# A change to a kernel

A Trainium2 kernel in raw Bass. Each change is traced through the code before it is run; then its result is given, and at the end why.

## The inputs

From the reference program:

~~~python
D_MODEL = 1024
BATCH = 1
SEQ = 512
DEPTH = 2
DEC_BATCH = 8
DEC_SEQ = 1
PAST_LEN = 1024
PAGE_SIZE = 128
HEAD_DIM = 64
N_FOX_HEADS = 8
N_RET_HEADS = 8
FOX_WIDTH = N_FOX_HEADS * HEAD_DIM
RET_WIDTH = N_RET_HEADS * HEAD_DIM
EVEN_IN = 3 * FOX_WIDTH + N_FOX_HEADS + 4 * RET_WIDTH
CONV_WIDTH = 3
D_FF = 2816
Q_BLOCK = 128
RET_CHUNK = 128
RET_ANGLE_BASE = 10000.0
N_EVEN = (DEPTH + 1) // 2
N_ODD = DEPTH // 2
N_MOD = 9
DEEPNORM_ALPHA = (2.0 * DEPTH) ** 0.25
DEEPNORM_BETA = (8.0 * DEPTH) ** -0.25
LN_EPS = 1e-5
GN_EPS = 1e-6
kernel_name = "fox_retnet_shortconv_macaron_deepnorm_adaln_step"
_drawn_inputs = setup_inputs
def setup_inputs(seed: int = 0) -> dict:
    key = jax.random.key(seed)
    k = jax.random.split(key, 24)
    def nrm(kk, shape, scale):
        return jax.random.normal(kk, shape, jnp.float32) * scale
    n_pages = PAST_LEN // PAGE_SIZE
    used = DEC_BATCH * n_pages
    n_phys = used + max(1, used // 4)
    page_table = jax.random.permutation(k[0], n_phys)[:used].reshape(DEC_BATCH, n_pages).astype(jnp.int32)
    d = D_MODEL
    return {
        "x_prompt": nrm(k[1], (BATCH, SEQ, d), 1.0),
        "x_sample": nrm(k[2], (DEC_BATCH, DEC_SEQ, d), 1.0),
        "cache_k": nrm(k[3], (N_EVEN, n_phys, PAGE_SIZE, N_FOX_HEADS, HEAD_DIM), 1.0),
        "cache_v": nrm(k[4], (N_EVEN, n_phys, PAGE_SIZE, N_FOX_HEADS, HEAD_DIM), 1.0),
        "cache_logf": jax.nn.log_sigmoid(3.0 + nrm(k[5], (N_EVEN, n_phys, PAGE_SIZE, N_FOX_HEADS), 1.0)),
        "state_ret": nrm(k[6], (N_EVEN, DEC_BATCH, N_RET_HEADS, HEAD_DIM, HEAD_DIM), 0.5),
        "state_conv": nrm(k[7], (N_ODD, DEC_BATCH, CONV_WIDTH - 1, d), 1.0),
        "page_table": page_table,
        "c_prompt": nrm(k[8], (BATCH, d), 1.0),
        "c_sample": nrm(k[9], (DEC_BATCH, d), 1.0),
        "w_ada": nrm(k[10], (DEPTH, d, N_MOD * d), 0.5 * d ** -0.5),
        "b_ada": nrm(k[11], (DEPTH, N_MOD * d), 0.01),
        "w_ffn_in": nrm(k[12], (DEPTH, 2, d, 2 * D_FF), d ** -0.5),
        "w_ffn_out": nrm(k[13], (DEPTH, 2, D_FF, d), DEEPNORM_BETA * D_FF ** -0.5),
        "ln_g": 1.0 + nrm(k[14], (DEPTH, 3, d), 0.01),
        "ln_b": nrm(k[15], (DEPTH, 3, d), 0.01),
        "w_in_even": nrm(k[16], (N_EVEN, d, EVEN_IN), d ** -0.5),
        "b_forget": 3.0 + nrm(k[17], (N_EVEN, N_FOX_HEADS), 0.5),
        "w_out_even": nrm(k[18], (N_EVEN, d, d), DEEPNORM_BETA * d ** -0.5),
        "w_in_odd": nrm(k[19], (N_ODD, d, 3 * d), d ** -0.5),
        "conv_w": nrm(k[20], (N_ODD, CONV_WIDTH, d), CONV_WIDTH ** -0.5),
        "w_out_odd": nrm(k[21], (N_ODD, d, d), DEEPNORM_BETA * d ** -0.5),
    }
def setup_inputs(seed=0):
    import zlib
    import numpy as np
    out = dict(_drawn_inputs(seed))
    spreads = {}
    factors = {'cache_k': 3.452, 'cache_logf': 23.76}
    for name, (base, spread) in spreads.items():
        noise = np.random.default_rng([zlib.crc32(name.encode()), seed]).standard_normal(out[name].shape)
        drawn = base * np.exp(spread * noise) if base else spread * noise
        out[name] = __import__('jax').numpy.asarray(drawn.astype(out[name].dtype))
    for name, factor in factors.items():
        out[name] = (out[name] * factor).astype(out[name].dtype)
    return out
~~~

## The kernel

This version passes the check below. Parts that the changes do not touch are left out, as marked.

~~~python
import concourse.bass as bass
from concourse import mybir
from contextlib import ExitStack
import numpy as np
D = 1024
KT = D // 128
SEQ = 512
NS = 8
HP, HS = SEQ // 2, NS // 2
HT = HP + HS
NTOK = SEQ + NS
DFF = 2816
FT = DFF // 128
FH = FT // 2
NSUB = 6
MT = 3 * KT
# ... lines 17 to 27 left out
LAG = 4
CENTRE = 1
MODULATE_AT = 6
NADA = 8
ADA_W = 256
# ... lines 33 to 38 stand in the diff
EVEN, ODD = 1, 4
CH_IN = {0: 2 * FT, 1: 28, 2: 2 * FT, 3: 2 * FT, 4: 24, 5: 2 * FT}
CH_OUT = {0: 2 * KT, 1: KT, 2: 2 * KT, 3: 2 * KT, 4: KT, 5: 2 * KT}
# ... lines 42 to 48 stand in the diff
    return ([(m, g) for m in ADAS[n] for g in range(GATE_GROUP)]
            + [(m, g) for m in ADAS[n] for g in range(GATE_GROUP, GROUPS)])
def turned_before(m, part):
    n = max(i for i in range(m) if m in ADAS[i])
    return groups_before(n) + ada_order(n).index((m, (GATE_GROUP if part == 0 else GROUPS) - 1)) + 1
def pieces_at(n):
    places = {0: (), 1: ((5, END), (5,)) * KT, 2: ((4, 8, END), (4, 8)) * KT}[len(ADAS[n])]
    slots = [(s, t) for s, ts in enumerate(places) for t in ts]
    at = {}
# ... lines 58 to 62 left out
def host_tables():
    p = np.arange(128)
    f = np.float32
    ident = np.eye(128, dtype=f)
# ... lines 67 to 90 left out
    four_parts = np.zeros((128, 9), f)
    for r in range(9):
        four_parts[r::32, r] = 1
    res = np.concatenate([ident, ones, ones / D, p[:, None].astype(f), gdec, tail.reshape(128, 32),
# ... lines 95 to 113 left out
def build_step(nc, a, out, last=NSUB):
# ... lines 115 to 122 left out
    with ctx:
        top = [(nc.sbuf_base + 31) // 32 * 32]
        def region(size):
            at = top[0]
# ... lines 127 to 129 left out
        def put(name, shape, dt, at):
            return nc.alloc_sbuf_tensor_at(name, shape, dt, offset=at)
# ... lines 132 to 139 left out
        R_H = region(2 * 4 * KT * NTOK)
        h_hi = put("h_hi", [128, KT, 2, HT], F32R, R_H)
        h_lo = put("h_lo", [128, KT, 2, HT], F32R, R_H + 4 * KT * NTOK)
        R_HID = region(2 * 4 * FT * NTOK)
# ... lines 144 to 148 left out
        R_ADA = region(4 * 4096)
        ada_w = put("ada_w", [128, NADA, KT // 2, ADA_W], F32, R_H)
        ada_sums = put("ada_sums", [128, 2, ADA_W], F32, R_ADA + 3 * 4096)
        R_TMP = region(5 * 4 * NTOK)
# ... lines 153 to 164 stand in the diff
        silu_a = put("silu_a", [128, 2, 2, HT], F32, R_TMP)
        gated = put("gated", [128, 2, 2, HT], F32, R_TMP + 8 * NTOK)
        tile_sum = put("tile_sum", [128, 2, HT], F32, R_TMP)
        mean = put("mean", [128, 2, HT], F32, R_TMP)
        shift = put("shift", [128, 2, HT], F32, R_TMP + 4 * NTOK)
# ... lines 170 to 172 left out
        res = new("res", [128, 1710])
        ident, ones, mean_w = res[:, 0:128], res[:, 128:256], res[:, 256:384]
# ... lines 175 to 180 left out
        four_parts = res[:, 1701:1710]
        unit = res[:, 1637:1701].rearrange("p (b c) -> p b c", b=8)
        own_head = res[:, 421:485].rearrange("p (h c) -> p h c", h=8)[:, :, 0:1]
        params = new("params", [128, 4 * 128])
        c_t = new("c_t", [128, KT, 9])
        c_act = new("c_act", [128, KT, 32])
        mod = new("mod", [128, 3, MT, 9])
        root_try = new("root_try", [128, 1])
        mod_b = new("mod_b", [128, KT, 9])
        samp8 = new("samp8", [128, 8])
        samp_t = new("samp_t", [128, KT, 8])
        eps_ln = new("eps_ln", [128, 1])
        LN_G, LN_B, CONV_W, C_AT = 144, 192, 256, 280
# ... lines 194 to 259 left out
        ps = ctx.enter_context(nc.psum_tensor("ps", [128, 8, 512], F32))
        def pair(q):
            return ps[:, 2 * q:2 * q + 2, 0:HT]
        consts_in = sem("consts_in")
        rows_in = sem("rows_in")
        x_rows_in = sem("x_rows_in")
        eps_ready = sem("eps_ready")
        params_t = sem("params_t")
        params_ready = sem("params_ready")
        c_ready = sem("c_ready")
        cond_ready = sem("cond_ready")
        x_t = sem("x_t")
        x_copied = sem("x_copied")
# ... lines 273 to 279 left out
        ada_used = sem("ada_used")
        mod_steps = sem("mod_steps")
# ... lines 282 to 297 left out
        first_full = [sem(f"first_full{k}") for k in range(6)]
# ... lines 299 to 307 left out
        rows_made = sem("rows_made")
        rows_copied = sem("rows_copied")
        c_blank = sem("c_blank")
        ada_turned = sem("ada_turned")
# ... lines 312 to 336 left out
        def is_first(i):
            return isinstance(i, int) and i == 0
        def turned_at(n, g):
            second = n in (2, 5)
            if g < GATE_GROUP:
                return (7, ADA_W + 72 + g * 18) if second else (6, g * 18)
            return (6, 144 + (g - GATE_GROUP) * 18) if second else (7, ADA_W + (g - GATE_GROUP) * 18)
# ... lines 344 to 355 left out
        ffn_in = {n: w_view(a["w_ffn_in"][n // 3, (n % 3) // 2]) for n in FFN}
# ... lines 357 to 362 left out
        def first_view(n, k):
            if n in FFN:
                return ffn_in[n][:, :, k * DFF:k * DFF + 128]
# ... lines 366 to 373 stand in the diff
                centre_tile(eng, t, part)
        def centre_tile(eng, t, part):
            eng.tensor_tensor(x[:, t], x[:, t], mean[:, :, :], ALU.subtract).then_inc(centred[part], 1)
# ... lines 377 to 386 stand in the diff
                                   ).then_inc(samp_mod, 1)
                pool.wait_ge(samp_mod, KT * n + t + 1)
                pool.tensor_tensor(h32[:, t, :, HP:HT], two(samp_t[:, t]), two(mod[:, m, t, 1:9]), ALU.add
# ... lines 390 to 393 left out
        def _(sp):
            def chunk(c, k, src, kt):
                if not (isinstance(c, int) and c < 2):
                    sp.wait_ge(chunk_cut, c - 1)
                sp.dma_start(raw[:, k, 0:kt, :], src).then_inc(raw_full[k], 16)
# ... lines 399 to 401 left out
            def first_chunk(n):
                if n < last:
                    chunk(chunks_before(n), 0, first_view(n, 0), KT)
            def piece(n, q):
# ... lines 406 to 412 stand in the diff
            def even_loads(chunk):
                c0 = chunks_before(EVEN)
# ... lines 415 to 428 left out
                sp.dma_start(page_row[:, :], a["page_table"].rearrange("b g -> (b g)").unsqueeze(0)).then_inc(ev("ids_in"), 16)
# ... lines 430 to 480 left out
                sp.wait_ge(ev("ret_state_ready"), 2)
# ... lines 482 to 488 stand in the diff
                     (1, 64, a["ln_b"].rearrange("l s (r c) -> (l s r) c", c=128)),
                     (2, 0, a["conv_w"].rearrange("o j (r c) -> (o j r) c", c=128)),
                     (2, 24, a["c_prompt"].rearrange("b (r c) -> (b r) c", c=128)),
                     (2, 32, a["c_sample"].rearrange("b (r c) -> (b r) c", c=128)),
# ... lines 493 to 520 stand in the diff
                        if s == 2 * KT - 4:
                            early_chunk(n)
                        chunk(chunks_before(n, True) + s, k, ffn_out[n][:, k * FH:(k + 1) * FH, m * 128:(m + 1) * 128], FH)
                        if s >= 2:
                            ahead = min(total, NADA // 2 * (s - 1) if s < 4 else NADA + (0, 3, 5)[len(ADAS[n])] * (s - 3) // 2)
# ... lines 526 to 534 left out
                else:
                    def body(i):
                        for j in range(2):
                            for k in range(3):
                                q = 3 * j + k
                                chunk(chunks_before(n) + i * 6 + q, q % 2,
                                      odd_in[:, :, bass.ds(i * 256 + (j * 128 + k * D), 128)], KT)
                    for q in range(2, 6):
                        at = q // 3 * 128 + q % 3 * D
# ... lines 544 to 548 left out
                def body(i):
                    for k in range(2):
                        chunk(chunks_before(n, True) + i * 2 + k, k, mixer_out[n][:, :, bass.ds((i * 2 + k) * 128, 128)], KT)
# ... lines 552 to 571 left out
                sp.wait_ge(ev("tails_stored"), 32)
# ... lines 573 to 578 stand in the diff
                pool.memset(later[:, :, NPG - 1:NPG], 0.0).then_inc(ev("later_ready"), 1)
                for g in range(NPG - 2, -1, -1):
                    pool.wait_ge(ev("later_ready"), NPG - 1 - g)
                    pool.tensor_tensor(later[:, :, g:g + 1], later[:, :, g + 1:g + 2], past[:, :, g + 1:g + 2], ALU.add
# ... lines 583 to 587 left out
            pool.memset(c_act[:, :, :], 0.0).then_inc(c_blank, 1)
            pool.memset(eps_ln[:, :], LN_EPS / ALPHA ** 2).then_inc(eps_ready, 1)
            pool.memset(eps_gn[:, :], GN_EPS).then_inc(eps_ready, 1)
# ... lines 591 to 602 left out
                    def body(i):
                        for k in range(2):
                            cut(chunks_before(n, second) + i * 2 + k, k, kt)
# ... lines 606 to 633 left out
        def _(pe):
            def product(c, k, q, kt, hi, lo, kt0=0, start=True, stop=True, between=None):
                pe.wait_ge(chunk_cut, c + 1)
                for t in range(kt):
                    if between:
                        between(t)
                    for step, (w, v) in enumerate(((w_hi, hi), (w_hi, lo), (w_lo, hi))):
                        for half in range(2):
                            mm = pe.matmul(ps[:, 2 * q + half, 0:HT], w[:, k, t, :], v[:, kt0 + t, half, :],
                                           start=start and t == 0 and step == 0,
# ... lines 644 to 650 stand in the diff
                bank, at = turned_at(m, g)
                for u in range(2):
                    mm = pe.matmul(ps[:, bank, at + u * 9:at + u * 9 + 9], ada_sums[:, i % 2, u * 128:(u + 1) * 128], four_parts,
                                   start=True, stop=True)
                mm.then_inc(ada_turned, 1)
            def piece(n, q, bank):
                if q % 2 == 0:
                    pe.wait_ge(ada_full[q // 2 % (NADA // 2)], (2 * groups_before(n) + q) // NADA * 32 + 32)
                for t in range(KT // 2):
                    at = q % 2 * (KT // 2) + t
                    mm = pe.matmul(ps[32 * t:32 * t + 32, bank, 0:ADA_W], c_act[:, at, :], ada_w[:, q % NADA, t, :],
                                   start=at < KT // 2, stop=at >= KT // 2)
                mm.then_inc(ada_used, 1)
# ... lines 664 to 674 left out
            def first_products(n, q0, q1):
# ... lines 676 to 683 stand in the diff
                            pe.wait_ge(h_lo_done, KT * n + t + 1)
                        hi, lo = (second_hi, second_lo) if k else (w_hi[:, 0], w_lo[:, 0])
                        for step, (w, v) in enumerate(((hi, h_hi), (hi, h_lo), (lo, h_hi))):
                            for half in range(2):
                                mm = pe.matmul(ps[:, 2 * q + half, 0:HT], w[:, t, :], v[:, t, half, :],
# ... lines 689 to 719 stand in the diff
                    pe.wait_ge(x_copied, t - 1)
                for j in range(4):
                    mm = pe.transpose(ps[:, 2 + t % 2, j * 128:(j + 1) * 128], x_rows[:, j, t * 128:(t + 1) * 128], ident)
                mm.then_inc(x_t, 1)
# ... lines 724 to 733 stand in the diff
                    mm = pe.matmul(ps[:, 4 + half, 0:HT], mean_w, tile_sum[:, half, :], start=True, stop=True)
                mm.then_inc(half_summed, 1)
            def norm_sums(n):
                after = range(GROUPS * len(ADAS[n]) - AFTER, GROUPS * len(ADAS[n])) if ADAS[n] else ()
# ... lines 738 to 758 left out
            def even_pe():
                c0 = chunks_before(EVEN)
                def body(i):
# ... lines 762 to 767 stand in the diff
                pe.wait_ge(ev("pool_in"), 32)
# ... lines 769 to 976 left out
                def body(i):
                    for j in range(2):
                        for k in range(3):
                            if is_first(i) and j == 0 and k < 2:
                                continue
                            m, q = i * 2 + j, 3 * j + k
                            if k == 0 and not is_first(i):
                                pe.wait_ge(ev("conv_steps"), m * 12 - 13)
                            if k == 1 and not (is_first(i) and j == 0):
                                pe.wait_ge(ev("cg_copied"), m)
                            if k == 2 and not (is_first(i) and j == 0):
                                pe.wait_ge(ev("conv_steps"), m * 12 - 9)
                            product(c0 + i * 6 + q, q % 2, ((1, 3)[j], 0, 2)[k], KT, h_hi, h_lo)
# ... lines 990 to 992 left out
            def tails():
                pe.wait_ge(ev("conv_steps"), 12 * KT + 1)
                pe.transpose(ps[:, 7, 0:128], tail_s[:, :, :, :].rearrange("p b j t -> p (b j t)"), ident)
                pe.transpose(ps[0:2 * KT, 7, 128:256], tail_p[:, :, :].rearrange("p j t -> p (j t)"), ident).then_inc(ev("tails_t"), 1)
# ... lines 997 to 1003 left out
            for n in range(last):
                if n in FFN:
                    f0 = FT * ffns_before(n)
                    def body(i):
                        for j in range(2):
                            for k in range(2):
                                if is_first(i) and j == 0:
# ... lines 1011 to 1022 stand in the diff
                    now = pieces_at(n)
                    def between(s, t):
                        if s == 0 and (0, t) in now and 0 in now[0, t]:
                            pe.wait_ge(gate_done, f0 + FT)
                        pieces(n, now.get((s, t), ()))
                    def body(i):
                        for j in range(2):
                            for k in range(2):
                                s = i * 4 + 2 * j + k
                                if k == 0 and not (n == 0 and is_first(i)):
                                    pe.wait_ge(drained, 2 * (KT * n + i * 2 + j - 1))
                                if s == 1:
                                    pe.wait_ge(hid_lo_done, f0 + FT)
                                product(chunks_before(n, True) + s, k, j, FH, hid_hi, hid_lo,
                                        kt0=k * FH, start=k == 0, stop=k == 1, between=lambda t: between(s, t))
                                if (i, j, k) == (EARLY // 2, 0, 0):
                                    shift_sums(n)
                                between(s, END)
                                last_turn(n, s)
                    second_product(n, body)
                else:
                    if n == EVEN:
                        even_pe()
                        hi, lo = h_hi, h_lo
                    else:
                        odd_pe()
                        hi, lo = mix_hi, mix_lo
                    def body(i):
                        for k in range(2):
                            pe.wait_ge(drained, 2 * (KT * n + i * 2 + k - 1))
                            product(chunks_before(n, True) + i * 2 + k, k, k, KT, hi, lo,
                                    between=mixed_ready if n == ODD and (i, k) == (0, 0) else None)
                            if (i, k) == (EARLY // 2, 0):
                                shift_sums(n)
                            if n == ODD and (i, k) == (0, 0):
                                tails()
# ... lines 1059 to 1075 left out
        def _(act):
# ... lines 1077 to 1080 left out
            def norm_act(n):
                act.wait_ge(mean_done, n + 1)
                act.activation(mean[:, :, :], pair(2), ACT.Identity).then_inc(mean_ready, 1)
# ... lines 1084 to 1088 left out
                act.wait_ge(eps_ready, 2)
                act.activation(dev, dev, ACT.Sqrt, bias=eps_ln[:, :]).then_inc(dev_done, 1)
                for i in after_groups(n)[1:]:
                    group_sums(n, i)
# ... lines 1093 to 1099 stand in the diff
                               bias=params[:, LN_B + n * KT + t:LN_B + n * KT + t + 1]).then_inc(ln_done, 1)
            def affine(n):
# ... lines 1102 to 1104 left out
                for t in range(KT):
                    if n + 1 == last:
                        act.wait_ge(normed, KT * n + t + 1)
# ... lines 1108 to 1119 stand in the diff
                    act.wait_ge(h32_samp, KT * n + t + 1)
                    act.activation(h_hi[:, t], h32[:, t], ACT.Identity).then_inc(h_hi_done, 1)
            def cut(n, c, k, kt, chunks=1):
# ... lines 1123 to 1125 left out
                act.activation(w_hi[:, k, 0:kt, :], raw[:, k, 0:kt, :], ACT.Identity).then_inc(hi_cut, chunks)
            def early_cut(n):
                if n + 1 < last:
                    act.wait_ge(early_full, 16 * (n + 1))
                    act.activation(early_hi[:, :, :], early_raw[:, :, :], ACT.Identity).then_inc(early_hi_cut, 1)
            def even_act():
                c0 = chunks_before(EVEN)
                def body(i, more=True):
                    for k in range(2):
                        m = i * 2 + k
                        if more:
                            cut(EVEN, c0 + m + 2, k, KT)
                        else:
                            act.wait_ge(chunk_used, c0 + m + 1)
                        tile = proj[:, bass.ds(m, 1)].rearrange("p a c -> p (a c)")
                        act.activation(tile[:, 0:SEQ].rearrange("p (h c) -> p h c", h=2), ps[:, 2 * k:2 * k + 2, 0:HP],
                                       ACT.Identity).then_inc(ev("copied"), 1)
                        act.activation(tile[:, SEQ:NTOK].rearrange("p (h c) -> p h c", h=2), ps[:, 2 * k:2 * k + 2, HP:HT],
                                       ACT.Identity).then_inc(ev("copied"), 1)
# ... lines 1145 to 1240 left out
                act.activation(hn_dev[:, :].rearrange("p (h c) -> p h c", h=2), ps[0:NH, 0:2, 0:HT], ACT.Sqrt,
                               bias=eps_gn[0:NH, :]).then_inc(ev("hn_dev_done"), 1)
# ... lines 1243 to 1280 left out
            def second_product(n):
# ... lines 1282 to 1285 left out
                def body(i):
                    for u in range(2 * per_tile):
# ... lines 1288 to 1305 left out
                        if i >= EARLY // 2 and tile_ends:
                            t = i * 2 + u // per_tile
                            if t == EARLY:
                                act.wait_ge(half_summed, n + 1)
                                act.activation(shift[:, :, :], pair(2), ACT.Identity, scale=KT / EARLY).then_inc(shift_ready, 1)
                            if t == KT - 1:
                                act.activation(root_try[:, :], eps_ln[:, :], ACT.Sqrt)
                            squares(n, SQUARES_WITH[t])
                act.wait_ge(chunk_used, c0)
                if n == EVEN:
# ... lines 1316 to 1329 stand in the diff
                               ACT.Identity).then_inc(x_copied, 1)
# ... lines 1331 to 1345 stand in the diff
                if n in FFN:
                    f0 = FT * ffns_before(n)
                    def body(i, final):
                        for j in range(2):
                            c = chunks_before(n) + i * 4 + 2 * j
                            kt = next_tiles(n, False) if final and j else KT
                            cut(n, c + 2, 0, kt)
                            if not (n == 0 and is_first(i)):
                                act.wait_ge(gate_done, f0 + i * 2 + j - 1)
                            act.activation(silu_a[:, j], pair(2 * j), ACT.Silu).then_inc(silu_done, 1)
# ... lines 1356 to 1361 stand in the diff
                    with act.Fori(1, FT // 2 - 1) as i:
                        body(i, False)
                    body(FT // 2 - 1, True)
# ... lines 1365 to 1371 left out
            for j in range(4):
                for g in range(2):
                    act.wait_ge(y_t, 2 * j + g + 1)
                    act.activation(y_rows[:, j, g * 512:(g + 1) * 512], ps[:, 2 + g, :], ACT.Identity).then_inc(y_copied, 1)
            act.wait_ge(y_t, 9)
            act.activation(ys_rows[:, :].rearrange("p (g c) -> p g c", g=2), ps[0:NS, 4:6, :], ACT.Identity).then_inc(y_copied, 1)
        @block.vector
# ... lines 1379 to 1409 stand in the diff
                dve.tensor_scalar(v, v, (0.5 if n in FFN else 1.0) / ALPHA, None, ALU.mult).then_inc(mod_steps, 1)
            def modulate(n):
                for t in range(KT):
                    if n:
# ... lines 1414 to 1419 stand in the diff
                            + (t if t < CENTRE else t - CENTRE) + 1)
                dve.tensor_tensor(x[:, t], x[:, t], pair(2), ALU.mult).then_inc(normed, 1)
            def low(n, t):
                dve.wait_ge(h_hi_done, KT * n + t + 1)
                dve.tensor_tensor(h_lo[:, t], h32[:, t], h_hi[:, t].bitcast(F32), ALU.subtract).then_inc(h_lo_done, 1)
            def residual(n, i, j, q):
# ... lines 1426 to 1430 left out
                dve.scalar_tensor_tensor(xt[:, :, 0:HP], ps[:, 2 * q:2 * q + 2, 0:HP], g[:, 0:1], xt[:, :, 0:HP],
                                         ALU.mult, ALU.add).then_inc(drained, 1)
# ... lines 1433 to 1435 left out
                dve.tensor_tensor(xt[:, :, HP:HT], xt[:, :, HP:HT], samp8[:, :].rearrange("p (h c) -> p h c", h=2),
                                  ALU.add).then_inc(samp_added, 1)
                s0 = (KT - 1) * n + t
# ... lines 1439 to 1461 left out
                def body(i):
                    for j in range(2):
                        product_done(i, j)
                        residual(n, i, j, j)
# ... lines 1466 to 1502 left out
            def chain(instruction):
# ... lines 1504 to 1509 stand in the diff
                chain(dve.tensor_copy(page_f[:, :], page_ids[:, :]))
# ... lines 1511 to 1514 left out
                dve.tensor_tensor(lf_a[:, 0:4, :], ps[:, 7, 0:4 * NH].rearrange("p (j h) -> p j h", j=4),
                                  b_fg[:, :].unsqueeze(1).to_broadcast([128, 4, NH]), ALU.add).then_inc(ev("fg_z"), 1)
                dve.tensor_tensor(lf_a[0:NS, 4, :], ps[0:NS, 7, 4 * NH:5 * NH], b_fg[0:NS, :], ALU.add).then_inc(ev("fg_z"), 1)
# ... lines 1518 to 1526 left out
                dve.tensor_tensor(sm["col"][0:NS, :].rearrange("p (b h) -> p b h", b=NS),
                                  logf[0:NS, 4:5, :].to_broadcast([NS, NS, NH]), delta, ALU.mult).then_inc(ev("lfnd_ready"), 1)
# ... lines 1529 to 1684 left out
            def odd_dve():
# ... lines 1686 to 1690 left out
                def body(i):
                    for j in range(2):
                        m = i * 2 + j
                        s0 = m * 12 + 1
# ... lines 1695 to 1710 left out
                        dve.scalar_tensor_tensor(z_s[:, :], old[1], w[1], z_s[:, :], ALU.mult, ALU.add).then_inc(steps, 1)
                        dve.wait_ge(steps, s0 + 7)
                        dve.scalar_tensor_tensor(z_s[:, :], old[0], w[0], z_s[:, :], ALU.mult, ALU.add).then_inc(steps, 1)
                        dve.wait_ge(steps, s0 + 8)
# ... lines 1715 to 1726 left out
            dve.wait_ge(params_t, 1)
            for k, r in ((0, 128), (1, 112), (2, 96), (3, 128)):
# ... lines 1729 to 1735 stand in the diff
                if n in FFN:
                    f0 = FT * ffns_before(n)
                    def body(i):
                        for j in range(2):
                            dve.wait_ge(chunk_used, chunks_before(n) + i * 4 + 2 * j + 2)
                            dve.wait_ge(silu_done, f0 + i * 2 + j + 1)
                            if not (n == 0 and is_first(i)):
                                dve.wait_ge(hid_hi_done, f0 + i * 2 + j - 1)
                            dve.tensor_tensor(gated[:, j], silu_a[:, j], pair(2 * j + 1), ALU.mult).then_inc(gate_done, 1)
                            dve.wait_ge(hid_hi_done, f0 + i * 2 + j + 1)
                            m = bass.ds(i * 2 + j, 1)
                            dve.tensor_tensor(hid_lo[:, m].rearrange("p a h c -> p (a h) c"), gated[:, j],
                                              hid_hi[:, m].rearrange("p a h c -> p (a h) c").bitcast(F32),
                                              ALU.subtract).then_inc(hid_lo_done, 1)
                    loop(dve, n == 0, FT // 2, body)
                    residuals(n, lambda i, j: dve.wait_ge(chunk_used, chunks_before(n, True) + i * 4 + 2 * j + 2))
                else:
                    (even_dve if n == EVEN else odd_dve)()
                    residuals(n, lambda i, j: dve.wait_ge(chunk_used, chunks_before(n, True) + i * 2 + j + 1))
# ... lines 1755 to 1785 left out
~~~

## The check

Each version is built for the chip and then run in the instruction-level simulator with its race detector on. The run must end, and the outputs must be finite and agree with the reference within bounds. A version can fail by a data race, a semaphore race, a deadlock, NaN or inf, wrong values, a read of memory that it has not written, or a refusal by the build. The simulator fills memory that was never written with NaN and refuses most reads of bytes that still belong to an earlier tile. The race detector takes semaphore waits and drains, with what follows from them, as order. Queue order serves between TensorE's matmuls and transposes, except in the row-tile case below; on another engine it does not order a compute instruction's write after an earlier compute instruction's read, whatever the distance. It also counts as data races, when nothing orders them, two engines on one PSUM bank and 32-partition quadrant, reads included; two matmuls from different row tiles of one tiling mode into one bank and quadrant; and two Pool instructions in which different Q7 cores both read or both write the same 16 partitions, the cores being counted from each operand's start partition. A wait on an engine's compute instruction covers its earlier compute instructions. Most reads of SBUF or PSUM bytes last written under another tensor's name are refused, padding included.

## Change 1, to the kernel above

~~~diff
--- before.py
+++ after.py
@@ -33,6 +33,7 @@
 GROUPS = MT * 128 // ADA_W
 GATE_GROUP = 2 * D // ADA_W
 AFTER = GROUPS - GATE_GROUP
+FIRST_LAG = 3
 ADAS = {0: (1, 2), 1: (), 2: (3,), 3: (4, 5), 4: (), 5: ()}
 END = FH
 FFN = (0, 2, 3, 5)
@@ -42,7 +43,7 @@
 def chunks_before(n, second=False):
     return sum(CH_IN[i] + CH_OUT[i] for i in range(n)) + (CH_IN[n] if second else 0)
 def mod_steps_before(n):
-    return 4 + 7 * (n - 1) if n else 0
+    return 7 * n
 def groups_before(n):
     return sum(GROUPS * len(ADAS[i]) for i in range(n))
 def ada_order(n):
@@ -153,12 +154,13 @@
         early_raw = put("early_raw", [128, KT, 128], F32, R_ADA)
         early_hi = put("early_hi", [128, KT, 128], F32R, R_ADA + 4096)
         early_lo = put("early_lo", [128, KT, 128], F32R, R_ADA + 8192)
-        ada_rows = put("ada_rows", [9, 4, 512], F32, R_TMP)
+        first_sums = put("first_sums", [128, GATE_GROUP, ADA_W], F32, R_TMP)
+        gate_sums = put("gate_sums", [128, 2, ADA_W], F32, R_TMP + 16 * NTOK)
         x_rows = put("x_rows", [128, 4, D], F32, R_H)
         p_rows = put("p_rows", [128, 4, 128], F32, R_H + 16384)
         s_rows = put("s_rows", [NS, D], F32, R_H + 16384 + 2048)
-        ada_first = put("ada_first", [128, 4, KT, 512], F32, R_HID + 4 * KT * NTOK)
-        ada_fifth = put("ada_fifth", [128, KT, 512], F32, R_ADA)
+        ada_first = put("ada_first", [128, GATE_GROUP, KT, ADA_W], F32, R_HID + 4 * KT * NTOK)
+        ada_gate = put("ada_gate", [128, 2, KT, ADA_W], F32, R_ADA)
         h32 = put("h32", [128, KT, 2, HT], F32, R_HID)
         y_rows = put("y_rows", [128, 4, D], F32, R_HID)
         ys_rows = put("ys_rows", [NS, D], F32, R_HID + 16384)
@@ -366,8 +368,17 @@
             return even_in[:, :, k * 128:(k + 1) * 128] if n == EVEN else odd_in[:, :, k * D:k * D + 128]
         def ada_view(n, count=1):
             return w_view(a["w_ada"][n // 3])[:, :, (n % 3) * MT * 128:(n % 3 + count) * MT * 128]
-        def first_ada(g):
-            return ada_fifth[:, :, :] if g == 4 else ada_first[:, g % 5]
+        def first_columns(i):
+            g = i % 2 * (GATE_GROUP // 2) + i // 2 if i < GATE_GROUP else i
+            return ada_view(0)[:, :, g * ADA_W:(g + 1) * ADA_W]
+        def first_ada(i):
+            return ada_gate[:, i - GATE_GROUP] if i in (GATE_GROUP, GATE_GROUP + 1) else ada_first[:, i % (GATE_GROUP + 2)]
+        def first_bank(i):
+            return 5 - i % 2 if i < GATE_GROUP else 7
+        def first_turned_at(i):
+            return (6 + i // 2 % 2, i % 2 * 18) if i < GATE_GROUP else (6, 36 + (i - GATE_GROUP) * 18)
+        def first_kept(i):
+            return first_sums[:, i] if i < GATE_GROUP else gate_sums[:, i % 2]
         def centre(eng, n, part):
             eng.wait_ge(mean_ready, n + 1)
             for t in range(*((0, CENTRE), (CENTRE, KT if n + 1 == last else KT - 1))[part]):
@@ -377,10 +388,10 @@
         two = lambda v: v.rearrange("p (h c) -> p h c", h=2)
         def modulate_samples(pool, n):
             m = n % 3
-            pool.wait_ge(mod_steps, mod_steps_before(n) + (5 if n else 2))
             if n == 0:
                 pool.wait_ge(x_copied, KT + 1)
             for t in range(KT):
+                pool.wait_ge(mod_steps, mod_steps_before(n) + (5 if n else 2 + t // 2))
                 if n:
                     pool.wait_ge(normed, KT * (n - 1) + t + 1)
                 pool.tensor_tensor(two(samp_t[:, t]), x[:, t, :, HP:HT], two(mod[:, m, KT + t, 1:9]), ALU.mult
@@ -406,7 +417,7 @@
                 if q < NADA:
                     sp.wait_ge(chunk_used, chunks_before(n, True))
                 else:
-                    sp.wait_ge(ada_used, MT + 2 * groups_before(n) + q - NADA + 1)
+                    sp.wait_ge(ada_used, GROUPS + 2 * groups_before(n) + q - NADA + 1)
                 half, (m, g) = q % 2 * (KT // 2), ada_order(n)[q // 2]
                 sp.dma_start(ada_w[:, q % NADA, :, :], ada_view(m)[:, half:half + KT // 2, g * ADA_W:(g + 1) * ADA_W]
                              ).then_inc(ada_full[q // 2 % (NADA // 2)], 16)
@@ -482,7 +493,12 @@
                 rp = out["ret_prompt"][0, 0].rearrange("(m t) d e -> t d m e", t=2)
                 for t in range(2):
                     store(sp, rp[t], ret_state[64 * t:64 * t + 64])
-            sp.dma_start(res[:, :], a["t_res"]).then_inc(consts_in, 16)
+            for lo, hi in ((0, 384), (1637, 1710)):
+                sp.dma_start(res[:, lo:hi], a["t_res"][:, lo:hi]).then_inc(consts_in, 16)
+            sp.dma_start(x_rows[:, :, :], a["x_prompt"][0].rearrange("(j p) n -> p j n", p=128)).then_inc(x_rows_in, 16)
+            sp.dma_start(s_rows[:, :], a["x_sample"][:, 0, :]).then_inc(x_rows_in, 16)
+            for k in range(2):
+                chunk(k, k, ffn_in[0][:, :, k * DFF:k * DFF + 128], KT)
             b_rows = a["b_ada"].rearrange("l (r c) -> (l r) c", c=128)
             parts = [(0, 0, b_rows[0:128]), (1, 0, b_rows[128:144]),
                      (1, 16, a["ln_g"].rearrange("l s (r c) -> (l s r) c", c=128)),
@@ -493,28 +509,25 @@
                      (3, 0, a["state_conv"].rearrange("o b j (r c) -> (o b j r) c", c=128))]
             for k, r, src in parts:
                 sp.dma_start(p_rows[r:r + src.shape[0], k, :], src).then_inc(rows_in, 16)
-            def first(g):
-                sp.dma_start(first_ada(g), ada_view(0)[:, :, g * 512:(g + 1) * 512]).then_inc(first_full[g], 16)
-            for g in range(2):
-                first(g)
-            sp.dma_start(x_rows[:, :, :], a["x_prompt"][0].rearrange("(j p) n -> p j n", p=128)).then_inc(x_rows_in, 16)
-            sp.dma_start(s_rows[:, :], a["x_sample"][:, 0, :]).then_inc(x_rows_in, 16)
-            for g in range(2, 4):
-                first(g)
-            for k in range(2):
-                chunk(k, k, ffn_in[0][:, :, k * DFF:k * DFF + 128], KT)
-            first(4)
-            sp.wait_ge(rows_made, 1)
-            first(5)
+            def first(i):
+                sp.dma_start(first_ada(i), first_columns(i)).then_inc(first_full[i // 2], 16)
+            for i in range(GATE_GROUP):
+                first(i)
             for n in range(last):
                 if n in FFN:
                     def body(i):
                         for k in range(2):
                             chunk(chunks_before(n) + i * 2 + k, k, ffn_in[n][:, :, bass.ds(i * 128 + k * DFF, 128)], KT)
-                    with sp.Fori(1, FT) as i:
+                    if n == 0:
+                        body(1)
+                        sp.wait_ge(rows_made, 2)
+                        for i in range(GATE_GROUP, GROUPS):
+                            first(i)
+                        sp.dma_start(res[:, 384:1637], a["t_res"][:, 384:1637]).then_inc(x_rows_in, 16)
+                    with sp.Fori(1 if n else 2, FT) as i:
                         body(i)
                     if n == 0:
-                        sp.wait_ge(rows_made, 6)
+                        sp.wait_ge(rows_made, GROUPS)
                     q, total = 0, 2 * GROUPS * len(ADAS[n])
                     for s in range(2 * KT):
                         m, k = s // 2, s % 2
@@ -573,6 +586,7 @@
         @block.gpsimd
         def _(pool):
             def even_pool():
+                pool.wait_ge(x_rows_in, 48)
                 pool.wait_ge(chunk_used, chunks_before(EVEN) + 28)
                 pool.wait_ge(ev("lf_past_ready"), 1)
                 past = lf_past[:, :, :, :].rearrange("p b h g -> p (b h) g")
@@ -644,7 +658,7 @@
                                            stop=stop and t == kt - 1 and step == 2)
                 mm.then_inc(chunk_used, 1)
             def turn_group(n, i):
-                pe.wait_ge(rows_copied, 6 + groups_before(n) + i + 1)
+                pe.wait_ge(rows_copied, GROUPS + groups_before(n) + i + 1)
                 m, g = ada_order(n)[i]
                 if m != n + 1 and g == GATE_GROUP:
                     pe.wait_ge(mod_steps, mod_steps_before(n + 1) + 1)
@@ -676,8 +690,12 @@
                 c = chunks_before(n)
                 pe.wait_ge(chunk_cut, c + 2)
                 second_hi, second_lo = (early_hi, early_lo) if n else (w_hi[:, 1], w_lo[:, 1])
-                for u in range(KT + LAG):
-                    for k, t, q in ((0, u, q0), (1, u - LAG, q1)):
+                lag = LAG if n else FIRST_LAG
+                for u in range(KT + lag):
+                    if n == 0 and u in (0, 2, 4):
+                        first_rows(u + 2)
+                        first_rows(u + 3)
+                    for k, t, q in ((0, u, q0), (1, u - lag, q1)):
                         if not 0 <= t < KT:
                             continue
                         if k == 0:
@@ -689,31 +707,34 @@
                                                start=t == 0 and step == 0, stop=t == KT - 1 and step == 2)
                         if t == KT - 1:
                             mm.then_inc(chunk_used, 1)
-                        if n == 0 and k == 0:
-                            first_rows(4 + t // 4, range(t % 4 * 2, t % 4 * 2 + 2))
-            pe.wait_ge(consts_in, 16)
-            pe.wait_ge(rows_in, 16 * 8)
+                    if n == 0 and u in (0, 2, 4):
+                        first_turned(u + 2)
+                        first_turned(u + 3)
+            def first_rows(i):
+                if i % 2 == 0:
+                    pe.wait_ge(first_full[i // 2], 32)
+                for t in range(KT):
+                    r = 32 * (t % 4)
+                    mm = pe.matmul(ps[r:r + 32, first_bank(i), 0:ADA_W], c_act[:, t, :], first_ada(i)[:, t, :],
+                                   start=t < KT // 2, stop=t >= KT // 2)
+                mm.then_inc(rows_made, 1)
+            def first_turned(i):
+                pe.wait_ge(rows_copied, i + 1)
+                if i in (4, 6):
+                    pe.wait_ge(mod_steps, i // 2)
+                bank, at = first_turned_at(i)
+                for u in range(2):
+                    mm = pe.matmul(ps[:, bank, at + u * 9:at + u * 9 + 9], first_kept(i)[:, u * 128:(u + 1) * 128], four_parts,
+                                   start=True, stop=True)
+                mm.then_inc(ada_used, 1)
+            def first_gates(t):
+                i = GATE_GROUP + t - 1
+                if GATE_GROUP < i <= GROUPS:
+                    first_turned(i - 1)
+                if GATE_GROUP <= i < GROUPS:
+                    first_rows(i)
+            pe.wait_ge(consts_in, 32)
             pe.matmul(ps[:, 4, 256:512], ident, res[:, 0:256], start=True, stop=True)
-            for k, r in ((0, 128), (1, 112), (2, 96), (3, 128)):
-                mm = pe.transpose(ps[:, 0, k * 128:k * 128 + r], p_rows[0:r, k, :], ident[0:r, 0:r])
-            mm.then_inc(params_t, 1)
-            def first_rows(g, tiles):
-                pe.wait_ge(first_full[g], 16)
-                for t in tiles:
-                    mm = pe.matmul(ps[0:9, (0, 1, 0, 1, 4, 5)[g], :], c_act[:, t, 0:9], first_ada(g)[:, t, :],
-                                   start=t == 0, stop=t == KT - 1)
-                if t == KT - 1:
-                    mm.then_inc(rows_made, 1)
-            def first_turned(g):
-                pe.wait_ge(rows_copied, g + 1)
-                for q in range(4 * g, 4 * g + 4):
-                    pe.transpose(ps[:, 6 if g < 4 else 7, q * 9:q * 9 + 9],
-                                 ada_rows[:, g % 4, (q % 4) * 128:(q % 4) * 128 + 128], ident[0:9, 0:9]).then_inc(ada_used, 1)
-            pe.wait_ge(cond_ready, 1)
-            first_rows(0, range(KT))
-            first_rows(1, range(KT))
-            first_turned(0)
-            first_turned(1)
             pe.wait_ge(x_rows_in, 32)
             for t in range(KT):
                 if t >= 2:
@@ -724,10 +745,16 @@
             for t in range(KT):
                 mm = pe.transpose(ps[:, 4, t * 8:t * 8 + 8], s_rows[:, t * 128:(t + 1) * 128], ident[0:8, 0:8])
             mm.then_inc(x_t, 1)
-            first_rows(2, range(KT))
-            first_rows(3, range(KT))
-            first_turned(2)
-            first_turned(3)
+            pe.wait_ge(rows_in, 16 * 8)
+            for k, r in ((0, 128), (1, 112), (2, 96), (3, 128)):
+                mm = pe.transpose(ps[:, 0, k * 128:k * 128 + r], p_rows[0:r, k, :], ident[0:r, 0:r])
+            mm.then_inc(params_t, 1)
+            pe.wait_ge(cond_ready, 1)
+            pe.wait_ge(x_copied, KT + 1)
+            first_rows(0)
+            first_rows(1)
+            first_turned(0)
+            first_turned(1)
             def shift_sums(n):
                 pe.wait_ge(summed, (KT - 1) * n + EARLY)
                 for half in range(2):
@@ -762,6 +789,7 @@
                     for k in range(2):
                         pe.wait_ge(ev("copied"), 2 * (i * 2 + k - 1))
                         product(c0 + i * 2 + k, k, k, KT, h_hi, h_lo)
+                pe.wait_ge(x_rows_in, 48)
                 first_products(EVEN, 0, 1)
                 pe.wait_ge(mod_steps, mod_steps_before(EVEN + 2))
                 body(1)
@@ -1011,12 +1039,14 @@
                                     continue
                                 if not (n == 0 and is_first(i)):
                                     pe.wait_ge(gate_done if k else silu_done, f0 + i * 2 + j - 1)
-                                product(chunks_before(n) + i * 4 + 2 * j + k, k, 2 * j + k, KT, h_hi, h_lo)
+                                gates = n == 0 and is_first(i) and k == 0
+                                if n == 0 and is_first(i) and k == 1:
+                                    pe.wait_ge(mod_steps, mod_steps_before(1))
+                                product(chunks_before(n) + i * 4 + 2 * j + k, k, 2 * j + k, KT, h_hi, h_lo,
+                                        between=first_gates if gates else None)
                     first_products(n, 0, 1)
-                    if n == 0:
-                        first_turned(4)
-                        first_turned(5)
-                    pe.wait_ge(mod_steps, mod_steps_before(n + 1))
+                    if n:
+                        pe.wait_ge(mod_steps, mod_steps_before(n + 1))
                     loop(pe, True, FT // 2, body)
                     pe.wait_ge(hid_lo_done, f0 + FH)
                     pe.wait_ge(silu_done, f0 + FT - 1)
@@ -1093,7 +1123,7 @@
             def after_groups(n):
                 return range(GROUPS * len(ADAS[n]) - AFTER, GROUPS * len(ADAS[n])) if ADAS[n] else ()
             def group_sums(n, i):
-                act.wait_ge(ada_used, MT + 2 * groups_before(n) + 2 * i + 2)
+                act.wait_ge(ada_used, GROUPS + 2 * groups_before(n) + 2 * i + 2)
                 act.activation(ada_sums[:, i % 2, :], ps[:, group_bank(n, i), 0:ADA_W], ACT.Identity).then_inc(rows_copied, 1)
             def affine_tile(n, t):
                 act.activation(x[:, t], x[:, t], ACT.Identity, scale=params[:, LN_G + n * KT + t:LN_G + n * KT + t + 1],
@@ -1108,12 +1138,16 @@
                     affine_tile(n, t)
             def modulate_act(n):
                 m = n % 3
-                act.wait_ge(mod_steps, mod_steps_before(n) + (5 if n else 2))
                 if n:
-                    act.wait_ge(ada_used, MT + 2 * groups_before(n))
+                    act.wait_ge(mod_steps, mod_steps_before(n) + 5)
+                    act.wait_ge(ada_used, GROUPS + 2 * groups_before(n))
                 for t in range(KT):
                     if n:
                         act.wait_ge(normed, KT * (n - 1) + t + 1)
+                    elif t % 2 == 0:
+                        copy_rows(t)
+                        copy_rows(t + 1)
+                        act.wait_ge(mod_steps, 2 + t // 2)
                     act.activation(h32[:, t, :, 0:HP], x[:, t, :, 0:HP], ACT.Identity, scale=mod[:, m, KT + t, 0:1],
                                    bias=mod[:, m, t, 0:1]).then_inc(h32_done, 1)
                     act.wait_ge(h32_done, KT * n + t + 1)
@@ -1316,14 +1350,13 @@
                     act.wait_ge(ev("cat_lo"), 10)
                 for i in range(KT // 2):
                     body(i)
-            act.wait_ge(c_ready, 1)
-            act.wait_ge(c_blank, 1)
-            act.activation(c_act[:, :, 0:9], c_t[:, :, :], ACT.Silu).then_inc(cond_ready, 1)
-            def copy_rows(g):
-                act.wait_ge(rows_made, g + 1)
-                act.activation(ada_rows[:, g % 4, :], ps[0:9, (0, 1, 0, 1, 4, 5)[g], :], ACT.Identity).then_inc(rows_copied, 1)
-            copy_rows(0)
-            copy_rows(1)
+            def copy_rows(i):
+                act.wait_ge(rows_made, i + 1)
+                if i >= GATE_GROUP + 2:
+                    act.wait_ge(ada_used, i - 1)
+                act.activation(first_kept(i), ps[:, first_bank(i), 0:ADA_W], ACT.Identity).then_inc(rows_copied, 1)
+            act.wait_ge(eps_ready, 1)
+            act.activation(root_try[:, :], eps_ln[:, :], ACT.Silu)
             for t in range(KT):
                 act.wait_ge(x_t, t + 1)
                 act.activation(x[:, t, :, 0:HP], ps[:, 2 + t % 2, :].rearrange("p (h c) -> p h c", h=2),
@@ -1331,15 +1364,14 @@
             act.wait_ge(x_t, KT + 1)
             act.activation(x[:, :, :, HP:HT], ps[:, 4, 0:64].rearrange("p (t h c) -> p t h c", t=KT, h=2),
                            ACT.Identity).then_inc(x_copied, 1)
-            copy_rows(2)
+            act.wait_ge(c_ready, 1)
+            act.wait_ge(c_blank, 1)
+            act.activation(c_act[:, :, 0:9], c_t[:, :, :], ACT.Silu).then_inc(cond_ready, 1)
             act.wait_ge(x_copied, KT + 1)
             for k in range(2):
                 cut(0, k, k, KT)
-            copy_rows(3)
             modulate_act(0)
-            copy_rows(4)
-            copy_rows(5)
-            act.wait_ge(ada_used, MT)
+            act.wait_ge(ada_used, GATE_GROUP)
             for n in range(last):
                 if n - 1 in (EVEN, ODD):
                     act.wait_ge(*((ev("kv_stored"), 32) if n - 1 == EVEN else (ev("tails_stored"), 32)))
@@ -1356,6 +1388,9 @@
                             cut(n, c + 3, 1, kt)
                             act.wait_ge(gate_done, f0 + i * 2 + j + 1)
                             act.activation(hid_hi[:, bass.ds(i * 2 + j, 1)].rearrange("p a h c -> p (a h) c"), gated[:, j], ACT.Identity).then_inc(hid_hi_done, 1)
+                            if n == 0 and is_first(i) and j == 0:
+                                for g in range(GATE_GROUP, GROUPS):
+                                    copy_rows(g)
                     body(0, False)
                     if n:
                         affine(n - 1)
@@ -1379,31 +1414,34 @@
         def _(dve):
             def modulation(n):
                 m, s0 = n % 3, mod_steps_before(n)
-                if n:
-                    dve.wait_ge(ada_turned, turned_before(n, 0))
-                else:
-                    dve.wait_ge(ada_used, 2 * KT)
+                dve.wait_ge(ada_turned, turned_before(n, 0))
                 add_bias(n, 0, 2 * KT)
                 dve.wait_ge(mod_steps, s0 + 1)
                 shift_m, scale_m = mod[:, m, 0:KT], mod[:, m, KT:2 * KT]
                 dve.tensor_scalar(scale_m, scale_m, 1.0, None, ALU.add).then_inc(mod_steps, 1)
                 dve.wait_ge(mod_steps, s0 + 2)
-                if n:
-                    g, b = (params[:, v + (n - 1) * KT:v + n * KT].unsqueeze(2).to_broadcast([128, KT, 9]) for v in (LN_G, LN_B))
-                    dve.tensor_tensor(mod_b[:, :, :], scale_m, b, ALU.mult).then_inc(mod_steps, 1)
-                    dve.wait_ge(mod_steps, s0 + 3)
-                    dve.tensor_tensor(scale_m, scale_m, g, ALU.mult).then_inc(mod_steps, 1)
-                    dve.tensor_tensor(shift_m, shift_m, mod_b[:, :, :], ALU.add).then_inc(mod_steps, 1)
+                g, b = (params[:, v + (n - 1) * KT:v + n * KT].unsqueeze(2).to_broadcast([128, KT, 9]) for v in (LN_G, LN_B))
+                dve.tensor_tensor(mod_b[:, :, :], scale_m, b, ALU.mult).then_inc(mod_steps, 1)
+                dve.wait_ge(mod_steps, s0 + 3)
+                dve.tensor_tensor(scale_m, scale_m, g, ALU.mult).then_inc(mod_steps, 1)
+                dve.tensor_tensor(shift_m, shift_m, mod_b[:, :, :], ALU.add).then_inc(mod_steps, 1)
+            def first_modulation(p):
+                dve.wait_ge(ada_used, 2 * p + 2)
+                dve.wait_ge(mod_steps, 1)
+                bias = params[:, 0:MT].rearrange("p (s q) -> p s q", s=3)[:, 0:2, 2 * p:2 * p + 2]
+                dve.tensor_tensor(mod[:, 0].rearrange("p (s q) c -> p s q c", s=3)[:, 0:2, 2 * p:2 * p + 2],
+                                  ps[:, 6 + p % 2, 0:36].rearrange("p (s q c) -> p s q c", s=2, q=2),
+                                  bias.unsqueeze(3).to_broadcast([128, 2, 2, 9]), ALU.add).then_inc(mod_steps, 1)
             def add_bias(n, q0, q1):
                 bias = params[:, n * MT + q0:n * MT + q1].unsqueeze(2).to_broadcast([128, q1 - q0, 9])
-                bank, at = turned_at(n, q0 * 128 // ADA_W) if n else (6 if q0 < 2 * KT else 7, 9 * q0)
+                bank, at = turned_at(n, q0 * 128 // ADA_W) if n else first_turned_at(GATE_GROUP)
                 dve.tensor_tensor(mod[:, n % 3, q0:q1], ps[:, bank, at:at + 9 * (q1 - q0)].rearrange("p (q c) -> p q c", c=9),
                                   bias, ALU.add).then_inc(mod_steps, 1)
             def gate(n):
                 if n:
                     dve.wait_ge(ada_turned, turned_before(n, 1))
                 else:
-                    dve.wait_ge(ada_used, MT)
+                    dve.wait_ge(ada_used, GROUPS)
                 add_bias(n, 2 * KT, MT)
                 dve.wait_ge(mod_steps, mod_steps_before(n + 1) - 1)
                 v = mod[:, n % 3, 2 * KT:MT]
@@ -1414,6 +1452,8 @@
                         normalise_tile(n - 1, t)
                     if t:
                         low(n, t - 1)
+                    if n == 0 and t % 2 == 0:
+                        first_modulation(t // 2)
                 low(n, KT - 1)
             def normalise_tile(n, t):
                 dve.wait_ge(centred[t >= CENTRE], (CENTRE if t < CENTRE else KT - CENTRE) * n
@@ -1504,6 +1544,7 @@
                 link(instruction)
                 rest()
             def even_dve():
+                dve.wait_ge(x_rows_in, 48)
                 dve.wait_ge(ev("fg_cut"), 1)
                 dve.tensor_tensor(fg_lo[:, :, :], w_fg[:, :, :], fg_hi[:, :, :].bitcast(F32), ALU.subtract).then_inc(ev("fg_cut"), 1)
                 dve.wait_ge(ev("pool_in"), 32)
@@ -1729,7 +1770,8 @@
                 dve.tensor_copy(params[:, k * 128:k * 128 + r], ps[:, 0, k * 128:k * 128 + r]).then_inc(params_ready, 1)
             dve.wait_ge(params_ready, 4)
             dve.tensor_copy(c_t[:, :, :], params[:, C_AT:C_AT + 72].rearrange("p (b t) -> p t b", b=9)).then_inc(c_ready, 1)
-            modulation(0)
+            scale_bias = params[:, KT:2 * KT]
+            dve.tensor_scalar(scale_bias, scale_bias, 1.0, None, ALU.add).then_inc(mod_steps, 1)
             modulate(0)
             gate(0)
             for n in range(last):
~~~

### Trace

1. The diff in order.
- Constants: `FIRST_LAG = 3`; `mod_steps_before(n)` becomes 7n. GROUPS=12, GATE_GROUP=8.
- Buffers: `ada_rows` gives way to `first_sums` (R_TMP) and `gate_sums` (R_TMP+16*NTOK); `ada_first` has 8 slots of 256 columns, `ada_gate` 2.
- Helpers: `first_columns`, `first_ada`, `first_bank` (5/4, then 7), `first_turned_at` (banks 6/7), `first_kept`.
- Pool: the `mod_steps` wait moves inside the tile loop; an `x_rows_in` 48 wait is added in `even_pool`.
- SP: `res` is split in three, loads are reordered, `body(1)` is peeled, gate loads follow `rows_made` 2.
- PE: row sums in column tiles, turns inside `first_products`, gates inside chunk 2's product, a `mod_steps` wait before chunk 3.
- Act: `copy_rows` inside `modulate_act`, gate copies after the first `hid_hi`.
- DVE: `first_modulation`, an in-place scale bias, `gate(0)` on `ada_used` GROUPS.

2. Space and aliasing. `first_sums` is 8*256*4 = 8192 bytes, and `gate_sums` covers 8320 to 10368 of the 10400 in R_TMP. `silu_a` and `gated` end at 8320, so only `first_sums` lies under them. Act waits `ada_used` 8 before its first Silu, after the eight turns that read `first_sums`. `ada_first` stays 65536 bytes and ends at 16640+65536 = 82176, inside 91520. `ada_gate` is 16384, exactly R_ADA. Slots 0 and 1 are refilled for i=10 and 11 only after `rows_made` 2, so their first readers are done.

3. Index check on the first columns. i=0 takes g=0 (shift tiles 0,1), i=1 takes g=4 (scale tiles 0,1), i=7 takes g=7. `first_modulation(p)` reads columns 0:36 as s=2, q=2, c=9 from bank 6+p%2, matching turns 2p and 2p+1. The +1 on `params[:, KT:2*KT]` supplies the unit in the scale. Gate turns 8..11 land at 36, 54, 72, 90 of bank 6, and `add_bias` reads 36:108. The numbers agree.

4. Do the row sums accumulate correctly? t=0..3 start in quadrants 0..3 and t=4..7 add to the same quadrants; `c_act` columns 9..31 are zeroed by Pool under `c_blank`. The Trainium skill's PSUM page says `first_mm` clears bits per bank and quadrant written, so the four groups in one bank are independent. `four_parts` sums partitions r, r+32, r+64, r+96. It is loaded by the 1637:1710 DMA under `consts_in` 32.

5. PSUM conflicts between DVE and PE. Turn 4 writes bank 6 after `mod_steps` 2 (modulation 0 done), and turn 6 writes bank 7 after `mod_steps` 3. Turn 8 in bank 6 and rows 8 in bank 7 follow `h_lo_done` 8, and `low(0, 7)` comes after `first_modulation(3)` on DVE. Banks 4 and 5 for chunk 2 follow turn 7, which waited `rows_copied` 8. The bank pairs are guarded.

6. Does the interleaving in `first_products` hang? u=0: PE issues rows 2 and 3, then needs `h_lo` of tile 0. Act copies rows 0 and 1 and waits `mod_steps` 2; DVE gives it after `ada_used` 2, already posted by turns 0 and 1. Turns 2 and 3 need `rows_copied` 4, which Act makes at t=2 before waiting `mod_steps` 3. u=2 is alike with 4,5. At u=4 turn 6 needs `rows_copied` 7, and Act copies it at t=6 after tile 5, whose modulation came from pair 2. `ada_used` reaches 8 and `mod_steps` 5. This part moves on.

7. Split constants. PE waits `x_rows_in` 32 before the row sums, and the third increment is issued only after `rows_made` 2, so it cannot meet that wait. `even_pe`, `even_pool` and `even_dve` wait 48. The SP's peeled `body(1)` waits `chunk_cut` 1 and 2, which do not need the gate loads.

8. Gates inside chunk 2. `first_gates(t)` gives i=7+t: t=1 rows 8; t=2 turn 8, rows 9; t=3 turn 9, rows 10; t=4 turn 10, rows 11; t=5 turn 11. PE at t=2 blocks on `pe.wait_ge(rows_copied, i + 1)` = 9, and only 8 have been posted so far. Who posts the ninth?

9. On Act, `modulate_act(0)` made copies 0..7. The ninth is in `if n == 0 and is_first(i) and j == 0: for g in range(GATE_GROUP, GROUPS): copy_rows(g)`. It stands after `act.wait_ge(gate_done, f0 + i * 2 + j + 1)`, here `gate_done` 1, and after the `hid_hi` activation. Act therefore needs `gate_done` 1 before copy 8.

10. Who posts `gate_done` 1? Only DVE's FFN body: `dve.tensor_tensor(gated[:, j], ...).then_inc(gate_done, 1)`, inside `for n in range(last)`. Ahead of that loop DVE runs `modulate(0)` and then `gate(0)`. `gate(0)` begins with `dve.wait_ge(ada_used, GROUPS)`, that is 12. Its queue is in order, so the gated product cannot pass that wait.

11. Could `ada_used` reach 12 otherwise? It stands at 8 after `first_products`. Turns 8..11 add the other four, each behind `rows_copied` 9..12. The other increments are in `piece`, later on PE's in-order queue. So PE waits for Act's copy 8, Act for `gate_done` 1, DVE in `gate(0)` for `ada_used` 12, and that for PE's turn 11. The cycle is closed.

12. Does a branch avoid it? Act's call is `body(0, False)`, with n=0 and j=0, and nothing printed copies gate rows earlier. Before the change, turns 4 and 5 on PE depended on copies that Act made before its loop, so `gate(0)` could finish first. The new placement of the copies after the `gate_done` wait loses this. Timing has no part in the cycle.

13. Weighing. The space, bank and index checks held, and no race was found in the printed lines. The three-engine cycle is certain on every schedule and comes in the first FFN, before any output is stored. The forecast is a deadlock, with PE at `rows_copied` 9, Act at `gate_done` 1 and DVE at `ada_used` 12.

Verdict before the run: it deadlocks (chance of passing: 3 in 100).

### Result

The version deadlocked.

~~~text
DeadlockException: Deadlock detected!
simulate(): machine quiescent with 46 timeline(s) still parked — deadlock:
  core 0 I-12788: parked on SemWait { wait: SyncWait { sync_type: semaphore, id: 124, ant_name: Some("gate_done"), wait_mode: sem_ge_imm, wait_value: Some(1), wait_reg: None }, receive_overhead_ns: 8 }
  core 0 I-14584: parked on SemWait { wait: SyncWait { sync_type: semaphore, id: 121, ant_name: Some("ada_used"), wait_mode: sem_ge_imm, wait_value: Some(12), wait_reg: None }, receive_overhead_ns: 7 }
  core 0 I-16593: parked on SemWait { wait: SyncWait { sync_type: semaphore, id: 115, ant_name: Some("chunk_cut"), wait_mode: sem_ge_reg, wait_value: None, wait_reg: Some("SP_tmp_195") }, receive_overhead_ns: 0 }
  core 0 I-2376: parked on SemWait { wait: SyncWait { sync_type: semaphore, id: 112, ant_name: Some("hi_cut"), wait_mode: sem_ge_reg, wait_value: None, wait_reg: Some("Pool_tmp_2373") }, receive_overhead_ns: 35 }
  core 0 I-3245: parked on SemWait { wait: SyncWait { sync_type: semaphore, id: 156, ant_name: Some("rows_copied"), wait_mode: sem_ge_imm, wait_value: Some(9), wait_reg: None }, receive_overhead_ns: 29 }
[cut]
~~~

## Trying a fix

Steps 9 to 11 found this fault. The message shows its three ends: `rows_copied` parked at 9, `gate_done` at 1 and `ada_used` at 12. A repair must let Act copy the gate rows before its `gate_done` wait, which keeps `gate(0)` ahead of DVE's products.

~~~diff
--- before.py
+++ after.py
@@ -1387,9 +1387,9 @@
                             act.activation(silu_a[:, j], pair(2 * j), ACT.Silu).then_inc(silu_done, 1)
                             cut(n, c + 3, 1, kt)
-                            act.wait_ge(gate_done, f0 + i * 2 + j + 1)
-                            act.activation(hid_hi[:, bass.ds(i * 2 + j, 1)].rearrange("p a h c -> p (a h) c"), gated[:, j], ACT.Identity).then_inc(hid_hi_done, 1)
                             if n == 0 and is_first(i) and j == 0:
                                 for g in range(GATE_GROUP, GROUPS):
                                     copy_rows(g)
+                            act.wait_ge(gate_done, f0 + i * 2 + j + 1)
+                            act.activation(hid_hi[:, bass.ds(i * 2 + j, 1)].rearrange("p a h c -> p (a h) c"), gated[:, j], ACT.Identity).then_inc(hid_hi_done, 1)
                     body(0, False)
                     if n:
~~~

Copies 8 to 11 now need only PE's rows and turns inside chunk 2, whose cut Act issued earlier. Turn 11 brings `ada_used` to 12, `gate(0)` brings `mod_steps` to 7, and chunk 3 and `gate_done` 1 follow. `gate_sums` lies beyond `silu_a` and `gated`, so the earlier copies overlap neither. The remaining risk is a fault hidden until now, such as a left-out reader of the split `res`; the repair more likely passes. Chance of passing: 80 in 100.

The patched version passed the check.

The run confirms that the cycle is gone and that no second fault stood behind it in the simulator; the patched version was not run on a chip. The patch cures the fault. It gives up Act's first `hid_hi` ahead of the gate copies.

The "must" in the text before the patch is too strong: `gate(0)` could instead follow DVE's first gated product, since that product reads banks 2 and 3 and not the gates.

## Why change 1 failed

The rule comes from the code: each queue passes its waits in order, so a copy placed behind a wait cannot supply what the poster of that wait needs first. Before the change, Act made copies 4 and 5 ahead of its loop, and neither stood behind `gate_done`. A chip would hang too (not run); the Trainium skill's page on debugging hangs names unsatisfiable semaphore waits as a cause.

The trace in hindsight. The forecast was right. Steps 8 to 11 decided it, and they hold. One statement is false. Step 2 says "Act waits `ada_used` 8 before its first Silu"; two Silu activations come earlier, into `root_try` and `c_act`, and the wait precedes only the first write of `silu_a`. The conclusion on `first_sums` stands. The patched version keeps the banks, sums, slots and split constants of steps 2 to 7, so its pass clears them in the simulator. The waits and increments of the cycle all stand in printed lines.

To carry over. When copies are moved behind a wait that another engine posts, check that this engine does not first wait, earlier on its own queue, for a count that those very copies feed; recount each semaphore at that point.
